# A change to a kernel

A Trainium2 kernel in raw Bass. Each change is traced through the code before it is run; then its result is given, and at the end why.

## The inputs

From the reference program:

~~~python
D_MODEL = 1024
BATCH = 1
SEQ = 256
DEPTH = 1
EPS = 1e-6
GDN_HEADS = 4
GDN_DK = 128
GDN_DV = 128
CONV_K = 4
CHUNK = 64
SWA_HEADS = 8
SWA_DH = 64
DILATED_BRANCHES = ((128, 1), (512, 4), (2048, 16))
SWA_BLOCK = 128
REL_BUCKETS = 32
REL_MAX_DIST = 2048
N_EXPERTS = 32
TOP_K = 4
D_FF = D_MODEL
SWIGLU_LIMIT = 7.0
SWIGLU_ALPHA = 1.702
MOE_BLOCK = 256
IN_WIDTHS = (GDN_HEADS * GDN_DK, GDN_HEADS * GDN_DK, GDN_HEADS * GDN_DV, GDN_HEADS * GDN_DV,
             GDN_HEADS, GDN_HEADS, SWA_HEADS * SWA_DH, SWA_HEADS * SWA_DH, SWA_HEADS * SWA_DH)
IN_DIM = sum(IN_WIDTHS)
CONV_DIM = 2 * GDN_HEADS * GDN_DK + GDN_HEADS * GDN_DV
MIX_WIDTH = GDN_HEADS * GDN_DV + SWA_HEADS * SWA_DH
kernel_name = 'hymba_gdn_dilated_swa_moe'
_drawn_inputs = setup_inputs
def setup_inputs(seed: int = 0) -> dict:
    key = jax.random.key(seed)
    ks = jax.random.split(key, 18)
    f32 = jnp.float32
    L = DEPTH
    nrm = jax.random.normal
    dt = jnp.exp(jax.random.uniform(ks[5], (L, GDN_HEADS), f32, math.log(1e-3), math.log(1e-1)))
    return {
        'x': nrm(ks[0], (BATCH, SEQ, D_MODEL), f32),
        'norm1_w': 1.0 + 0.05 * nrm(ks[1], (L, D_MODEL), f32),
        'w_in': nrm(ks[2], (L, D_MODEL, IN_DIM), f32) * D_MODEL ** -0.5,
        'conv_w': nrm(ks[3], (L, CONV_K, CONV_DIM), f32) * CONV_K ** -0.5,
        'a_log': jnp.log(jax.random.uniform(ks[4], (L, GDN_HEADS), f32, 1.0, 16.0)),
        'dt_bias': dt + jnp.log(-jnp.expm1(-dt)),
        'gdn_norm_w': 1.0 + 0.05 * nrm(ks[6], (L, GDN_DV), f32),
        'q_norm_w': 1.0 + 0.05 * nrm(ks[7], (L, SWA_DH), f32),
        'k_norm_w': 1.0 + 0.05 * nrm(ks[8], (L, SWA_DH), f32),
        'rel_bias': 0.5 * nrm(ks[9], (REL_BUCKETS, SWA_HEADS), f32),
        'w_out': nrm(ks[10], (L, MIX_WIDTH, D_MODEL), f32) * MIX_WIDTH ** -0.5,
        'norm2_w': 1.0 + 0.05 * nrm(ks[11], (L, D_MODEL), f32),
        'w_router': nrm(ks[12], (L, D_MODEL, N_EXPERTS), f32) * D_MODEL ** -0.5,
        'b_router': 0.01 * nrm(ks[13], (L, N_EXPERTS), f32),
        'w_gate_up': nrm(ks[14], (L, N_EXPERTS, D_MODEL, 2 * D_FF), f32) * D_MODEL ** -0.5,
        'b_gate_up': 0.01 * nrm(ks[15], (L, N_EXPERTS, 2 * D_FF), f32),
        'w_down': nrm(ks[16], (L, N_EXPERTS, D_FF, D_MODEL), f32) * D_FF ** -0.5,
        'b_down': 0.01 * nrm(ks[17], (L, N_EXPERTS, D_MODEL), f32),
    }
def setup_inputs(seed=0):
    import zlib
    import numpy as np
    out = dict(_drawn_inputs(seed))
    spreads = {}
    factors = {'k_norm_w': 4.171, 'b_gate_up': 8.0, 'b_down': 8.0}
    for name, (base, spread) in spreads.items():
        noise = np.random.default_rng([zlib.crc32(name.encode()), seed]).standard_normal(out[name].shape)
        drawn = base * np.exp(spread * noise) if base else spread * noise
        out[name] = __import__('jax').numpy.asarray(drawn.astype(out[name].dtype))
    for name, factor in factors.items():
        out[name] = (out[name] * factor).astype(out[name].dtype)
    return out
~~~

## The kernel

This version passes the check below. Parts that the changes do not touch are left out, as marked.

~~~python
import math
from contextlib import ExitStack
import concourse.bass as bass
import numpy as np
from concourse import mybir
ALU = mybir.AluOpType
ACT = mybir.ActivationFunctionType
AX_X = mybir.AxisListType.X
F32 = mybir.dt.float32
I32 = mybir.dt.int32
U32 = mybir.dt.uint32
P = 128
EPS = 1e-6
HG, DK = 4, 128
# ... lines 15 to 18 left out
N_EXP, TOP_K = 32, 4
LIMIT, ALPHA = 7.0, 1.702
FINE_BLOCKS = 10
LATE_BLOCKS, LAST_ORDER = 20, 24
TABLE_BLOCK = 12
SLOTS = 64
# ... lines 25 to 66 left out
GDN_SEQ = [(t, s) for kind, t, s in ORDER if kind == "gdn"]
# ... lines 68 to 71 left out
class Tally:
    def __init__(self, eng, sem):
        self.eng, self.sem, self.n = eng, sem, 0
    def mark(self, ins):
        ins.then_inc(self.sem, 1)
        self.n += 1
    def step(self, ins):
        self.mark(ins)
        self.eng.wait_ge(self.sem, self.n)
def hybrid_layer(nc, x, norm1_w, w_in, conv_w, a_log, dt_bias, gdn_norm_w, q_norm_w, k_norm_w,
                 rel_bias, w_out, norm2_w, w_router, b_router, w_gate_up, b_gate_up, w_down,
                 b_down, dist_table, out):
    S, D = x.shape[1], x.shape[2]
    T = S // P
    KT = D // P
# ... lines 87 to 89 left out
    MAXB = N_EXP + (S * TOP_K - N_EXP) // SLOTS + 1
# ... lines 91 to 93 left out
    with ExitStack() as ctx:
        def sb(name, shape, dt=F32):
            return ctx.enter_context(nc.sbuf_tensor(name, shape, dt))
        def sem(name):
            return ctx.enter_context(nc.semaphore(name))
        SLOT = 2048
# ... lines 100 to 112 left out
        qkT = sb("qkT", [P, 2, HS // 2, S])
# ... lines 114 to 121 left out
        ones = sb("ones", [P, P])
        ucum = sb("ucum", [P, P])
        ustr = sb("ustr", [P, P])
        m_in, m_out, m_tri = (gate[:, 1, P * i:P * (i + 1)] for i in range(3))
        iota_p = sb("iota_p", [P, P])
# ... lines 127 to 134 left out
        rows_sel = sb("rows_sel", [P, P])
        nrows = rows_sel[0:2 * KT, :]
        w12 = sb("w12", [P, 2 * KT])
        w2p = sb("w2p", [P, KT])
        nrm = sb("nrm", [P, 8, 32])
# ... lines 140 to 142 left out
        win_at = sb("win_at", [1, MAXB], I32)
# ... lines 144 to 153 left out
        MAT = [dict(N=mats[:, 3 * t + 0], L=mats[:, 3 * t + 1], A=mats[:, 3 * t + 2],
                    D=zpm[:, 3 * t + 0], E=zpm[:, 3 * t + 1], F=zpm[:, 3 * t + 2],
# ... lines 156 to 158 left out
        fdist = pt[0:HS, 0, 0:TW]
        dtab = pt[0:REL_BUCKETS + 1, 1, 0:TW]
        wout = store[:, REST + 4 * SLOT:REST + 8 * SLOT].rearrange("p (k n) -> p k n", n=D)
# ... lines 162 to 175 stand in the diff
        GB = qk[:, 2, 256 + T * MAXB:256 + 2 * T * MAXB].rearrange("p (t b) -> p t b", t=T)
        r3 = qk[:, 3]
        tables = store[0:N_EXP, REST - 1024:REST - 512]
        top = [r3[:, 16 * t:16 * t + 8] for t in range(T)]
# ... lines 180 to 184 left out
        rm = [RM[:, t, 0:N_EXP] for t in range(T)]
        gates = [GB[:, t, 0:N_EXP] for t in range(T)]
        share = [r3[:, 320 + 32 * t:352 + 32 * t] for t in range(T)]
# ... lines 188 to 191 left out
        more, end, beg, cnt, extra_at = (col[0:N_EXP, c:c + 1] for c in (24, 25, 26, 27, 28))
        minus_one = col[0:N_EXP, 3:4]
        within, beyond = (tables[:, 192 + P * i:192 + P * (i + 1)] for i in range(2))
        win_of, jump = r3[:, 448:480], r3[:, 480:512]
        at = [left[t][:, 0:N_EXP] for t in range(T)]
        pos4 = nrm[:, 7, 8:16]
        bank = [ctx.enter_context(nc.psum_tensor(f"bank{i}", [P, 512], F32)) for i in range(8)]
        swa_s = [bank[5], bank[6]]
        fd_dram = nc.dram_tensor("bias_by_distance", [HS, P, TW], F32, kind="Internal").ap()
        ld_x = [sem(f"ld_x{t}") for t in range(T)]
        ld_nrows, ld_w2p, ld_ba, ld_small, ld_rel = (
            sem(n) for n in ("ld_nrows", "ld_w2p", "ld_ba", "ld_small", "ld_rel"))
        ld_win = [sem(f"ld_win{i}") for i in range(4)]
        ld_first = sem("ld_first")
# ... lines 206 to 212 stand in the diff
        w12_psum, w12_ready, wr_ready = sem("w12_psum"), sem("w12_ready"), sem("wr_ready")
        x_sq, diag_ready, xT_psum, xnT_ready = sem("x_sq"), sem("diag_ready"), sem("xT_psum"), sem("xnT_ready")
        dist_psum, dist_ready, cw_ready = (sem(n) for n in ("dist_psum", "dist_ready", "cw_ready"))
        z_psum, z_evac, ba_psum = sem("z_psum"), sem("z_evac"), sem("ba_psum")
        ba_fold = sem("ba_fold")
        dec_dve, dec_act, g_ready, ug_ready = sem("dec_dve"), sem("dec_act"), sem("g_ready"), sem("ug_ready")
        gc_psum, gcrow_psum, gap_ready, e_ready = (
            sem(n) for n in ("gc_psum", "gcrow_psum", "gap_ready", "e_ready"))
        swa_sq, swa_ss, swa_root, swa_normed = sem("swa_sq"), sem("swa_ss"), sem("swa_root"), sem("swa_normed")
        qkT_psum = sem("qkT_psum")
        conv_ready, silu_ready, gsilu = sem("conv_ready"), sem("silu_ready"), sem("gsilu")
        l2_sq, l2_psum, l2_root, l2_done = sem("l2_sq"), sem("l2_psum"), sem("l2_root"), sem("l2_done")
        gdn_psum, gdn_dve, gdn_act = sem("gdn_psum"), sem("gdn_dve"), sem("gdn_act")
        s_psum, s_max, p_exp, p_ready, pt_psum, pt_ready, o_psum, o_ready = (
            sem(n) for n in ("s_psum", "s_max", "p_exp", "p_ready", "pt_psum", "pt_ready", "o_psum", "o_ready"))
        h_psum, h_ready, h_sq, h_rstd, hn_ready, hT_psum, hT_left, hT_right = (
            sem(n) for n in ("h_psum", "h_ready", "h_sq", "h_rstd", "hn_ready", "hT_psum", "hT_left", "hT_right"))
        lg_psum, lg_max, lg_exp, mask_ready, gates_ready, gT_psum, gT_ready = (
            sem(n) for n in ("lg_psum", "lg_max", "lg_exp", "mask_ready", "gates_ready", "gT_psum", "gT_ready"))
        cnt_psum, nb_ready, end_psum, rank_psum, rt_psum, rt_ready, tab_psum, tab_ready = (
            sem(n) for n in ("cnt_psum", "nb_ready", "end_psum", "rank_psum", "rt_psum", "rt_ready", "tab_psum",
                             "tab_ready"))
        w_used = sem("w_used")
        wgu_used, wdn_used = sem("wgu_used"), sem("wdn_used")
        g_min, sig_ready, act_ready, actT_psum, actT_ready = (
            sem(n) for n in ("g_min", "sig_ready", "act_ready", "actT_psum", "actT_ready"))
# ... lines 239 to 244 stand in the diff
            sem(n) for n in ("counts_ready", "off_psum", "win_ready", "pad_ready", "chosen_ready", "ch_psum",
                             "held", "xs_ready"))
        up_step, out_left, out_right, st_right = (sem(n) for n in ("up_step", "out_left", "out_right", "st_right"))
        block = ctx.enter_context(nc.Block())
# ... lines 249 to 255 stand in the diff
            if slot < 4:
                return slot * SLOT + odd * 4 * SLOT
            if slot < 8:
                return REST + (slot - 4) * SLOT + odd * 8 * SLOT
            return REST + (slot - 4) * SLOT
        def piece(j):
            at = slot_at(2 * (j % 4))
            return store[:, at:at + 2 * SLOT].rearrange("p (k n) -> p k n", n=512)
        def heads(ap, h=HG):
            return ap.rearrange("p (h n) -> p h n", h=h)
        def wide(cols, n):
            return cols.unsqueeze(2).to_broadcast([cols.shape[0], cols.shape[1], n])
        def each_head(mask):
            return mask.unsqueeze(1).to_broadcast([P, HG, P])
        def h_rows(t, k):
            return hn[:, t, k * P:(k + 1) * P]
# ... lines 272 to 288 left out
        def _(sp):
# ... lines 290 to 296 left out
            for j, c0 in enumerate(PIECES):
# ... lines 298 to 302 left out
                if j == 3:
                    sp.wait_ge(dist_ready, 1)
                    sp.dma_start(fd_dram, fdist.unsqueeze(1).to_broadcast([HS, P, TW])).then_inc(st_dist, 16)
# ... lines 306 to 310 left out
            for i in (3, 0, 1, 2):
                sp.wait_ge(z_psum, 2 * (3 if i == 3 else 4 + i) + 3)
                sp.dma_start(tile_dst(i), expert_tile(slice(0, 1), i)).then_inc(ld_tile[i], 16)
            sp.wait_ge(ld_tile[2], 16)
            sp.dma_start(tile_dst(2, 1), expert_tile(slice(1, 2), 2)).then_inc(ld_tile[2], 16)
            sp.dma_start(extra[:, D:], expert_tile(slice(1, 2), 4)[:, D:]).then_inc(ld_extra, 16)
# ... lines 317 to 319 left out
            sp.dma_start(side[:, 0:SLOT], expert_tile(slice(1, 2), 3)[:, 0:SLOT]).then_inc(ld_side, 16)
            sp.wait_ge(o_psum, 6)
            sp.wait_ge(gdn_dve, DVE_DONE[1, 12])
            sp.dma_start(tile_dst(1, 1), expert_tile(slice(1, 2), 1)).then_inc(ld_tile[1], 16)
# ... lines 324 to 326 left out
            for c in range(2):
                rows = slice(2 * N_EXP + N_EXP * c, 3 * N_EXP + N_EXP * c)
                sp.dma_start(bdn[rows, :], b_down[0][:, c * 512:(c + 1) * 512]).then_inc(ld_moe, 16)
            sp.wait_ge(pt_psum, 6)
            sp.wait_ge(gdn_dve, DVE_DONE[1, "N"])
            sp.dma_start(side[:, SLOT:], expert_tile(slice(1, 2), 3)[:, SLOT:]).then_inc(ld_tile[3], 16)
            sp.wait_ge(gdn_psum, PE_DONE[1, 13])
            sp.dma_start(tile_dst(0, 1), expert_tile(slice(1, 2), 0)).then_inc(ld_tile[0], 16)
            sp.dma_start(extra[:, 0:D], expert_tile(slice(1, 2), 4)[:, 0:D]).then_inc(ld_extra, 16)
            sp.wait_ge(w_used, 1)
            sp.dma_start(tile_dst(5), expert_tile(slice(0, 1), 5)).then_inc(ld_tile[5], 16)
            sp.wait_ge(h_psum, 2 * T)
            sp.dma_start(tile_dst(4), expert_tile(slice(0, 1), 4)).then_inc(ld_tile[4], 16)
            def expert_of(b):
                return sp.value_load(nbl[0:1, bass.ds(b, 1)], min_val=0, max_val=N_EXP - 1)
            def load_down(m, e, off):
                for hf in range(2):
                    sp.wait_ge(wdn_used, 2 * m + (2 * off + hf - 1))
                    sp.dma_start(tile_dst(4 + hf), expert_tile(bass.ds(e, 1), 4 + hf)).then_inc(ld_tile[4 + hf], 16)
            def load_early(m):
                for i in range(4):
                    sp.wait_ge(wgu_used, 4 * m + i - 3)
                    sp.wait_ge(ld_tile[i], 16 * m + 16)
                    sp.dma_start(tile_dst(i, (m + 1) % 2), expert_tile(slice(m + 1, m + 2), i)).then_inc(ld_tile[i], 16)
                for hf in range(2):
# ... lines 352 to 354 left out
                    sp.wait_ge(wdn_used, 2 * m if hf else 1)
                    sp.dma_start(tile_dst(4 + hf), expert_tile(slice(e, e + 1), 4 + hf)).then_inc(ld_tile[4 + hf], 16)
            def load_block(m, e, e_next, down_at, whole, off=0, tiled=None):
                odd = sp.value_load(parity[0:1, bass.ds(m + (off + 1), 1)], min_val=0, max_val=1)
                for half in range(2):
                    if half == down_at:
                        load_down(m, e, off)
                    if whole:
                        sp.wait_ge(wgu_used, 4 * m + (4 * off + 2 * half - 2))
# ... lines 364 to 367 left out
                    for i in (2 * half, 2 * half + 1):
                        sp.wait_ge(wgu_used, 4 * m + (4 * off + i - 3))
# ... lines 370 to 392 left out
            load_block(five_less, expert_of(five_less + 1), expert_of(three_less), 0, False, off=1, tiled=FINE_BLOCKS)
            load_block(four_less, expert_of(three_less), e_two_less, 0, False, off=1, tiled=FINE_BLOCKS + 1)
            load_block(three_less, e_two_less, e_last, 2, False, off=1, tiled=FINE_BLOCKS + 2)
            odd = sp.value_load(parity[0:1, bass.ds(three_less + 1, 1)], min_val=0, max_val=1)
# ... lines 397 to 404 stand in the diff
                sp.dma_start(out[0, t * P:(t + 1) * P, 0:512], hx[:, t, 0:512]).then_inc(st_out, 16)
            sp.wait_ge(st_out, 16 * T)
            sp.wait_ge(st_right, 16 * T)
        @block.gpsimd
        def _(pool):
# ... lines 410 to 446 left out
            for u in range(2 * T):
                pool.wait_ge(z_evac, evacuated(u + 7))
                if u < 2:
                    pool.wait_ge(l2_psum, u + 1)
# ... lines 451 to 457 stand in the diff
            act.dma_start(nrows[0:KT, :], norm1_w.rearrange("a (k p) -> (a k) p", p=P)).then_inc(ld_nrows, 16)
            act.dma_start(nrows[KT:2 * KT, :], norm2_w.rearrange("a (k p) -> (a k) p", p=P)).then_inc(ld_nrows, 16)
            act.dma_start(rel[0:REL_BUCKETS, :], rel_bias).then_inc(ld_rel, 16)
# ... lines 461 to 479 left out
            for dst, src in small:
                act.dma_start(dst, src).then_inc(ld_small, 16)
# ... lines 482 to 484 left out
            def evac(u):
                act.wait_ge(z_psum, {1: 1, 0: 2}.get(u, u + 1))
# ... lines 487 to 590 left out
            for kind, a, s in ORDER:
# ... lines 592 to 602 left out
                elif kind == "gdn":
# ... lines 604 to 611 left out
                    elif s in ACT_STAGES:
                        act.wait_ge(gdn_psum, PE_DONE[a, s])
                        dst = {3: "E", 4: "N", 5: "E", 7: "N", 8: "E", 9: "N"}[s]
# ... lines 615 to 639 left out
            def gated(b):
                act.wait_ge(g_min, b + 1)
                act.activation(sg, gt, ACT.Sigmoid, scale=ALPHA).then_inc(sig_ready, 1)
            def evacuate(b):
                act.wait_ge(SGT_psum, b + 1)
                act.copy(SGT, bank[7][:, 0:S]).then_inc(SGT_ready, 1)
            def window(b):
                at8 = act.value_load(win_at[0:1, bass.ds(b, 1)], min_val=0, max_val=KT * S * TOP_K)
                act.wait_ge(wgu_used, 4 * b)
                act.copy(xgT.rearrange("p (i h s) -> p i h s", i=4, h=2),
                         flow[:, bass.ds(at8, KT * SLOTS)].rearrange("p (s h i) -> p i h s", h=2, i=4)
                         ).then_inc(xgT_ready, 1)
            def output(b, src, dst=yb):
                act.wait_ge(wdn_used, 2 * b + 2)
                act.copy(dst, src[:]).then_inc(y_ready, 1)
            def expert_block(b):
                gated(b)
# ... lines 657 to 665 stand in the diff
                    act.wait_ge(xs_ready, 2 * pair + (2 * i + 2))
# ... lines 667 to 672 stand in the diff
            act.wait_ge(rt_psum, 1)
            for t in range(T):
                Tally(act, gT_ready).mark(act.copy(gT[t], bank[6][:, t * P:(t + 1) * P]))
            Tally(act, rmT_ready).mark(act.copy(rmT, bank[6][0:N_EXP, S:2 * S].rearrange("e (t n) -> e t n", t=T)))
            expert_block(TABLE_BLOCK)
# ... lines 678 to 686 left out
            act.copy(SGT_last, bank[6][:, 0:S]).then_inc(SGT_ready, 1)
# ... lines 688 to 695 left out
        def _(dve):
# ... lines 697 to 734 left out
            def convolve(u):
                dve.wait_ge(z_evac, evacuated(u))
                pair = (CONV_AT[u], CONV_AT[u] + 1)
# ... lines 738 to 771 left out
            for t in range(T):
                dve.wait_ge(gcrow_psum, t + 1)
                for h in range(HG):
# ... lines 775 to 779 left out
                    last = dve.scalar_tensor_tensor(out=MAT[t]["A"][:, c], in0=row, scalar=gd[:, 5, t, h:h + 1],
# ... lines 781 to 795 left out
            sr = Tally(dve, S_ready)
            def h_add(t):
                for hf in range(2):
                    dve.wait_ge(h_psum, 2 * t + hf + 1)
# ... lines 800 to 804 left out
            def router(t):
                dve.wait_ge(h_sq, t + 1)
                hrr.step(dve.reciprocal(nrm[:, 1, 2 + t:3 + t], nrm[:, 1, t:t + 1]))
                dve.wait_ge(lg_psum, t + 1)
# ... lines 809 to 815 left out
                st.mark(dve.tensor_scalar(gone[t], left[t][:, 0:N_EXP], 1e38, -ABSENT, ALU.is_gt, ALU.mult))
                lm.step(dve.tensor_scalar(nrm[:, 7, t:t + 1], top[t][:, 0:1], -1.0, None, ALU.mult))
            def place(t):
# ... lines 819 to 825 stand in the diff
                st.step(dve.reduce_sum(nrm[:, 7, 2 + t:3 + t], share[t], AX_X))
                st.step(dve.reciprocal(nrm[:, 7, 4 + t:5 + t], nrm[:, 7, 2 + t:3 + t]))
                st.mark(dve.tensor_scalar(gates[t], share[t], nrm[:, 7, 4 + t:5 + t], None, ALU.mult))
            n_exp = 0
            for kind, a, s in ORDER:
                if kind == "z":
                    if 8 <= a <= 10:
                        u = a - 8
                        dve.wait_ge(swa_sq, u + 1)
                        ss.mark(dve.reduce_sum(nrm[:, 2, 8 * u:8 * u + 8], heads(sc[:, u % 2], HS), AX_X))
# ... lines 836 to 879 left out
                        st.step(dve.tensor_copy(m["D"], X[:]))
# ... lines 881 to 885 left out
                        st.step(dve.tensor_copy(m["D"], Y[:]))
# ... lines 887 to 892 left out
                        gdn.mark(dve.tensor_copy(m["D"], Y[:]))
                    elif s == "K":
                        st.step(dve.tensor_tensor(heads(m["I"]), heads(Y[:]), wide(gd[:, 10, t], P), ALU.mult))
# ... lines 896 to 903 left out
                            st.mark(dve.tensor_tensor(heads(m["I"]), heads(Y[:]), wide(gd[:, 8, t], P), ALU.mult))
# ... lines 905 to 910 left out
                            gdn.mark(dve.tensor_copy(m["D"], X[:]))
                        else:
                            st.step(dve.tensor_tensor(heads(m["F"]), heads(Y[:]), wide(gd[:, 7, t], P), ALU.mult))
                            gdn.mark(dve.tensor_tensor(m["D"], X[:], m["F"], ALU.add))
# ... lines 915 to 921 left out
                        st.step(dve.tensor_tensor(heads(m["D"]), heads(m["D"]), wide(nrm[:, 6, 4 * t:4 * t + 4], P),
                                                  ALU.mult))
                        gdn.mark(dve.tensor_tensor(m["D"], m["D"], gate[:, t], ALU.mult))
# ... lines 925 to 962 left out
            dve.tensor_copy(oh_cur, oh4[:, 0:1].to_broadcast([P, SLOTS])).then_inc(oh_ready, 1)
            st.mark(dve.memset(minus_one, -1.0))
            h_add(1)
# ... lines 966 to 1000 stand in the diff
                    st.step(dve.tensor_scalar(pos4, pos4, -float(P), None, ALU.add))
                both(lambda t: dve.tensor_scalar(chosen[t], iota_p[:], pos4[:, 4 * t:4 * t + 1], None, ALU.is_equal))
                for k in range(1, TOP_K):
                    for t in range(T):
                        ins = dve.scalar_tensor_tensor(out=chosen[t], in0=iota_p[:],
                                                       scalar=pos4[:, 4 * t + k:4 * t + k + 1], in1=chosen[t],
                                                       op0=ALU.is_equal, op1=ALU.add)
                        if k == TOP_K - 1:
                            cr.mark(ins)
                        elif t:
                            st.step(ins)
                        else:
                            st.mark(ins)
            xs = Tally(dve, xs_ready)
            hold, hd = (up, sg), Tally(dve, held)
            def sorted_half(chunk, half):
                at = KT * P * chunk
                return flow[:, at:at + KT * P].rearrange("p (s k) -> p k s", k=KT)[:, 4 * half:4 * half + 4]
            def sorted_rows(chunk):
                for half in range(2):
                    dve.wait_ge(ch_psum, 16 if chunk == 7 else 2 * chunk + half + 1)
                    src, w2 = heads(bank[6 - half][:]), wide(w2p[:, 4 * half:4 * half + 4], P)
                    if chunk == 6:
                        hd.mark(dve.tensor_tensor(heads(hold[half]), src, w2, ALU.mult))
# ... lines 1025 to 1031 stand in the diff
                                            iota_p[:, 0:SLOTS].unsqueeze(1).to_broadcast([P, 2, SLOTS]),
                                            RM[:, t, bass.ds(b, 1)], GB[:, t, bass.ds(b, 1)],
                                            ALU.is_equal, ALU.mult)
                ins.then_inc(SG_ready, 1)
                if beside is not None:
                    beside()
                dve.wait_ge(wgu_used, 4 * b + 4)
                dve.tensor_scalar(gt, bank[4][:], LIMIT, None, ALU.min).then_inc(g_min, 1)
                dve.tensor_scalar(up, bank[5][:], LIMIT, -LIMIT, ALU.min, ALU.max).then_inc(up_step, 1)
                dve.wait_ge(up_step, 2 * b + 1)
                dve.wait_ge(g_min, b + 1)
                dve.scalar_tensor_tensor(out=up, in0=up, scalar=1.0, in1=gt, op0=ALU.add,
                                         op1=ALU.mult).then_inc(up_step, 1)
                if not last:
                    dve.tensor_copy(oh_cur, oh4[:, bass.ds(b + 1, 1)].to_broadcast([P, SLOTS])
                                    ).then_inc(oh_ready, 1)
                dve.wait_ge(up_step, 2 * b + 2)
                dve.wait_ge(sig_ready, b + 1)
                dve.tensor_tensor(gt.rearrange("q (c r) -> q r c", c=4), up.rearrange("q (r c) -> q r c", c=4),
                                  sg.rearrange("q (r c) -> q r c", c=4), ALU.mult).then_inc(act_ready, 1)
                dve.wait_ge(actT_psum, b + 1)
# ... lines 1053 to 1060 stand in the diff
            for half in range(2):
                xs.mark(dve.tensor_copy(sorted_half(6, half), heads(hold[half])))
            dve.wait_ge(xs_ready, 16)
            with dve.Fori(FINE_BLOCKS, TABLE_BLOCK) as b:
# ... lines 1065 to 1113 left out
        def _(pe):
# ... lines 1115 to 1148 left out
            def unit(u, ks=range(KT), cs=(0, 1)):
                if ks[0] or cs[0]:
                    dst = bank[z_bank(u)]
                elif u in LATE_UNITS:
                    take_shared(("z", u, None))
                    dst = bank[z_bank(u)]
                else:
                    dst = ring_bank(u)
# ... lines 1157 to 1229 left out
            def project(i, ks):
                t, hf = divmod(i, 2)
                for k in ks:
                    lhsT = mix_gdn[:, k] if k < HG else mix_swa[:, k - HG]
                    last = mm(bank[H_BANK[i]][:], lhsT[:, t * P:(t + 1) * P],
                              wout[:, k, hf * 512:(hf + 1) * 512], start=k == HG, stop=k == HG - 1)
                return last
            def add_residual(t, hf):
                mm(bank[2 * t + hf][:], ident[:], hx[:, t, 512 * hf:512 * (hf + 1)], start=True, stop=False,
                   skip_group_check=True)
            def add_mixture(t):
                pe.wait_ge(gT_ready, t + 1)
                for hf in range(2):
                    rows = slice(2 * N_EXP + N_EXP * hf, 3 * N_EXP + N_EXP * hf)
                    mm(bank[2 * t + hf][:], gT[t][rows, :], bdn[rows, :], start=False, stop=False,
                       skip_group_check=True)
# ... lines 1246 to 1264 left out
            def ranks(t):
                pe.wait_ge(mask_ready, t + 1)
                ins = mm(bank[7][:, 32 * t:32 * t + N_EXP], ustr[:], mask[t], start=t == 0, stop=True,
                         skip_group_check=True)
                if t == 0:
                    ins = mm(bank[7][:, 32:64], ones[:], mask[0], start=False, stop=False, skip_group_check=True)
# ... lines 1271 to 1279 stand in the diff
                    halved = ("y", a, None) in ORDER
                    if kind == "y":
                        unit(a, range(KT // 2))
# ... lines 1283 to 1299 left out
                if kind == "f":
                    pe.wait_ge(swa_normed, a + 1)
                    dst = ring_bank(f"f{a}")
# ... lines 1303 to 1326 left out
                if kind == "gdn":
                    t, m = a, MAT[a]
                    X, Y, Z = bank[2 * t], bank[2 * t + 1], bank[4]
                    at = GDN_SEQ.index((t, s))
                    before = [q for q in GDN_SEQ[:at] if q[0] == t]
                    if before:
                        pe.wait_ge(gdn_dve, DVE_DONE[before[-1]])
                        if ACT_DONE[before[-1]]:
                            pe.wait_ge(gdn_act, ACT_DONE[before[-1]])
# ... lines 1336 to 1338 left out
                    def product(dst, lhsT, rhs, start=True, stop=True):
                        for h in range(HG):
                            c = slice(h * P, (h + 1) * P)
                            last = mm(dst[:, c], lhsT(h) if callable(lhsT) else lhsT[:, c],
                                      rhs(h) if callable(rhs) else rhs[:, c], start=start, stop=stop)
                        return last
                    def flip(dst, src):
                        for h in range(HG):
                            c = slice(h * P, (h + 1) * P)
                            last = tp(dst[:, c], src(h) if callable(src) else src[:, c], ident[:])
# ... lines 1349 to 1398 left out
                if kind == "S":
# ... lines 1400 to 1402 left out
                    for i in range(2 if g >= 2 else 4):
                        r = i % 2
                        pair, qt0, n = (g - 2, 1, S) if g >= 2 else (2 * g + i // 2, 0, P)
# ... lines 1406 to 1444 left out
            for t in range(T):
                ins = mm(bank[3][0:N_EXP, 0:1], mask[t], ones[:, 0:1], start=t == 0, stop=t == T - 1)
            Tally(pe, cnt_psum).mark(ins)
            add_residual(0, 1)
# ... lines 1449 to 1461 stand in the diff
                    pe.wait_ge(chosen_ready, T * c + T)
                if isinstance(c, int) and c == 7:
                    pe.wait_ge(held, half + 1)
                elif not isinstance(c, int) or c:
                    pe.wait_ge(xs_ready, 2 * c + (half - 1))
                for i in range(4):
                    for t in range(T):
                        ins = mm(bank[6 - half][:, i * P:(i + 1) * P], h_rows(t, 4 * half + i), chosen[t],
                                 start=t == 0, stop=t == T - 1)
                ins.then_inc(ch_psum, 1)
            def combine(final=False, ts=range(T)):
                turned, y = (SGT_last, yb_last) if final else (SGT, yb)
                for t in ts:
                    for hf in range(2):
                        last = mm(bank[2 * t + hf][:], turned[SLOTS * hf:SLOTS * (hf + 1), t * P:(t + 1) * P],
                                  y[SLOTS * hf:SLOTS * (hf + 1), :], start=False, stop=False,
                                  skip_group_check=True)
                        if final:
                            last.then_inc(acc_done, 1)
# ... lines 1481 to 1503 left out
            def block_tables():
                pe.wait_ge(tab_ready, 7)
                for t in range(T):
                    c = slice(t * MAXB, (t + 1) * MAXB)
                    mm(bank[6][:, c], rmT[:, t], oh, start=True, stop=False)
                    mm(bank[6][:, c], ones[0:N_EXP, :], ohr, start=False, stop=True)
                    mm(bank[6][:, 128 + t * MAXB:128 + (t + 1) * MAXB], gT[t][0:N_EXP, :], oh,
                       start=True, stop=True)
# ... lines 1512 to 1519 stand in the diff
                for c, (dst, hf, c0) in enumerate(order):
                    mm(dst[SLOTS * hf:SLOTS * (hf + 1), :], oh_cur[N_EXP * c:N_EXP * (c + 1), :],
                       bgu[N_EXP * c:N_EXP * (c + 1), :], start=True, stop=False)
                for k in range(KT):
                    if k % 4 == 0:
                        pe.wait_ge(ld_tile[k // 2], 16 * (b + 1))
                    elif k % 4 == 2 and not whole:
# ... lines 1527 to 1537 stand in the diff
                    if k in beside:
                        beside[k]()
            def turn_gates(b, dst=bank[7]):
# ... lines 1541 to 1544 left out
            def turn_act(b):
                pe.wait_ge(act_ready, b + 1)
                for c in range(4):
# ... lines 1548 to 1560 stand in the diff
                last = last_at is not None
                dst, turned = (bank[5], actT_last) if last else (bank[7], actT)
                at = last_at if last else slot_at(8)
                early = isinstance(b, int) and b < 2
                if early and (b, half) == (1, 0):
                    pe.wait_ge(ld_extra, 32)
# ... lines 1567 to 1574 stand in the diff
                    c = (f % 4) * P + (f // 4) * SLOTS
                    for hf in range(2):
                        ins = mm(dst[SLOTS * hf:SLOTS * (hf + 1), :], turned[:, c:c + SLOTS],
# ... lines 1578 to 1592 stand in the diff
            def expert_block(b, odd, chunk=None):
                gate_up(b, odd)
                pe.wait_ge(y_ready, b)
                combine()
                rest(b, chunk)
            def later_block(b, odd, tiled=None):
                gate_up(b, odd, whole=tiled is None, tiled=tiled)
                pe.wait_ge(y_ready, b)
                combine()
                rest(b)
            def table_block(b, odd):
                turn_tables()
                gate_up(b, odd, whole=True, beside={1: later_blocks, 3: block_rows, 5: block_tables})
                pe.wait_ge(y_ready, b)
# ... lines 1607 to 1610 left out
            def last_two(b, odd):
                gate_up(b, odd, tiled=FINE_BLOCKS + 2)
                pe.wait_ge(y_ready, b)
                combine()
                turns(b)
                gate_up(b + 1, 1 - odd, tiled=FINE_BLOCKS + 3)
                down(b, 0)
# ... lines 1618 to 1637 stand in the diff
            expert_block(FINE_BLOCKS - 2, 0, 5)
            expert_block(FINE_BLOCKS - 1, 1, 6)
            with pe.Fori(FINE_BLOCKS // 2, TABLE_BLOCK // 2) as pair:
                later_block(2 * pair, 0)
# ... lines 1642 to 1677 left out
~~~

## The check

Each version is built for the chip and then run in the instruction-level simulator with its race detector on. The run must end, and the outputs must be finite and agree with the reference within bounds. A version can fail by a data race, a semaphore race, a deadlock, NaN or inf, wrong values, a read of memory that it has not written, or a refusal by the build. The simulator fills memory that was never written with NaN and refuses most reads of bytes that still belong to an earlier tile. The race detector takes semaphore waits and drains, with what follows from them, as order. Queue order serves between TensorE's matmuls and transposes, except in the row-tile case below; on another engine it does not order a compute instruction's write after an earlier compute instruction's read, whatever the distance. It also counts as data races, when nothing orders them, two engines on one PSUM bank and 32-partition quadrant, reads included; two matmuls from different row tiles of one tiling mode into one bank and quadrant; and two Pool instructions in which different Q7 cores both read or both write the same 16 partitions, the cores being counted from each operand's start partition. A wait on an engine's compute instruction covers its earlier compute instructions. Most reads of SBUF or PSUM bytes last written under another tensor's name are refused, padding included.

## Change 1, to the kernel above

~~~diff
--- before.py
+++ after.py
@@ -162,14 +162,15 @@
         bgu = store[:, REST - 512:REST]
         cv = flow[:, 2 * T * D + 2 * SLOT:].rearrange("p (m n) -> p m n", n=512)
         pad, xgT, gt, up, sg, actT = (cv[:, m] for m in range(6))
+        xgT_second = pad
         qk = qkT[:].rearrange("p a b s -> p (a b s)").rearrange("p (m n) -> p m n", n=512)
         actT_last, SGT_last, yb_last = pad, xgT[:, 0:S], sg
         yb = qk[:, 0]
         wr = yb[:, 0:KT * N_EXP].rearrange("p (k e) -> p k e", e=N_EXP)
         bdn = store[:, REST - 1024:REST - 512]
         SGT = qk[:, 1, 0:S]
-        SEL = qk[:, 1, S:S + T * SLOTS].rearrange("p (t s) -> p t s", t=T)
-        chosen = [qk[:, 1, S:S + P], rows_sel[:]]
+        SEL = [qk[:, 1, S:S + P], rows_sel[:]]
+        chosen = SEL
         oh_cur = qk[:, 1, S + T * SLOTS:S + T * SLOTS + SLOTS]
         SG = qk[:, 2, 0:T * 2 * SLOTS].rearrange("p (t s) -> p t s", t=T)
         RM = qk[:, 2, 256:256 + T * MAXB].rearrange("p (t b) -> p t b", t=T)
@@ -206,7 +207,7 @@
         ld_wout, ld_wr, ld_moe = sem("ld_wout"), sem("ld_wr"), sem("ld_moe")
         ld_tile = [sem(f"ld_tile{i}") for i in range(6)]
         ld_extra, ld_side = sem("ld_extra"), sem("ld_side")
-        ld_end = [sem(f"ld_end{i}") for i in range(3)]
+        ld_end = [sem(f"ld_end{i}") for i in range(4)]
         st_dist, ld_bias, st_out = sem("st_dist"), sem("ld_bias"), sem("st_out")
         consts, rel_one = sem("consts"), sem("rel_one")
         dve_step, act_step, pool_step = sem("dve_step"), sem("act_step"), sem("pool_step")
@@ -239,6 +240,7 @@
         nbl_psum, rmT_ready, gT_made = sem("nbl_psum"), sem("rmT_ready"), sem("gT_made")
         S_ready, SG_ready, oh_ready, SGT_psum, SGT_ready = (
             sem(n) for n in ("S_ready", "SG_ready", "oh_ready", "SGT_psum", "SGT_ready"))
+        first_ready = sem("first_ready")
         xgT_psum, xgT_ready, y_ready, acc_done, out_ready = (
             sem(n) for n in ("xgT_psum", "xgT_ready", "y_ready", "acc_done", "out_ready"))
         counts_ready, off_psum, win_ready, pad_ready, chosen_ready, ch_psum, held, xs_ready = (
@@ -249,7 +251,7 @@
         win = w_in[0].rearrange("(k p) n -> p k n", p=P)
         PIECES = [512, 0, 1024, C_SWA, C_SWA + 512, C_SWA + 1024, C_GATE]
         CONV_AT = {1: 4, 2: 6, 3: 0, 4: 2, 5: 8, 6: 10}
-        H_BANK, TURN_BANK = [1, 0, 5, 6], [1, 0, 2, 3]
+        H_BANK, TURN_BANK, FIRST_BANK = [1, 0, 5, 6], [1, 0, 2, 3], [6, 2]
         L2_SQ = [sc[:, 0], sc[:, 1], a1m[:, 2], a1m[:, 3]]
         L2_BANK = [2, 3, 0, 1]
         def slot_at(slot, odd=0):
@@ -397,8 +399,8 @@
             dst, src = [tile_dst(i, odd) for i in range(2)], [expert_tile(bass.ds(e_last, 1), 4 + i) for i in range(2)]
             sp.wait_ge(wgu_used, 4 * three_less + 6)
             sp.dma_start(dst[0], src[0]).then_inc(ld_end[0], 16)
-            for i in range(2):
-                c = slice(i * SLOT, (i + 1) * SLOT)
+            for i, (f, n) in enumerate(((0, 2), (2, 1), (3, 1))):
+                c = slice(f * D, (f + n) * D)
                 sp.dma_start(dst[1][:, c], src[1][:, c]).then_inc(ld_end[1 + i], 16)
             for t in range(T):
                 sp.wait_ge(out_left, t + 1)
@@ -451,7 +453,7 @@
                 else:
                     pool.wait_ge(swa_ss, u - 1)
                 sq.mark(pool.tensor_tensor(sc[:, u % 2], zswa[:, u], zswa[:, u], ALU.mult))
-            pool.wait_ge(lg_psum, T)
+            pool.wait_ge(wgu_used, 8)
             Tally(pool, pad_ready).mark(pool.memset(pad, 0.0))
         @block.scalar
         def _(act):
@@ -657,9 +659,16 @@
                 evacuate(b)
                 window(b + 1)
                 output(b, bank[7])
-            act.wait_ge(pad_ready, 1)
+            gated(0)
+            evacuate(0)
+            output(0, bank[7])
+            gated(1)
+            evacuate(1)
             act.wait_ge(win_ready, 1)
-            with act.Fori(0, FINE_BLOCKS // 2) as pair:
+            act.wait_ge(xs_ready, 4)
+            window(2)
+            output(1, bank[7])
+            with act.Fori(1, FINE_BLOCKS // 2) as pair:
                 for i in range(2):
                     gated(2 * pair + i)
                     evacuate(2 * pair + i)
@@ -667,6 +676,7 @@
                     window(2 * pair + (i + 1))
                     output(2 * pair + i, bank[7])
             act.wait_ge(xs_ready, 16)
+            act.wait_ge(pad_ready, 1)
             with act.Fori(FINE_BLOCKS, TABLE_BLOCK) as b:
                 expert_block(b)
             act.wait_ge(gT_psum, 1)
@@ -819,7 +829,9 @@
                 dve.wait_ge(rank_psum, t + 1)
                 st.step(dve.scalar_tensor_tensor(out=rm[t], in0=bank[7][:, 32 * t:32 * t + N_EXP], scalar=ABSENT,
                                                  in1=gone[t], op0=ALU.add, op1=ALU.add))
-                sr.mark(dve.tensor_scalar(SEL[:, t, :], iota_p[:, 0:SLOTS], rm[t][:, 0:1], None, ALU.is_equal))
+                sr.mark(dve.tensor_tensor(SEL[t].rearrange("p (b s) -> p b s", b=2),
+                                          iota_p[:, 0:SLOTS].unsqueeze(1).to_broadcast([P, 2, SLOTS]),
+                                          wide(rm[t][:, 0:2], SLOTS), ALU.is_equal))
             def shares(t):
                 dve.wait_ge(lg_exp, t + 1)
                 st.step(dve.tensor_tensor(share[t], ex[t], mask[t], ALU.mult))
@@ -966,35 +978,41 @@
             h_right(1)
             router(1)
             place(1)
-            w2_wide = w2p[:].rearrange("p (h i) -> p i h", i=4).unsqueeze(3).to_broadcast([P, 4, 2, SLOTS])
-            def turned_rows():
-                return dve.tensor_tensor(xgT.rearrange("p (i h s) -> p i h s", i=4, h=2),
-                                         bank[6][:].rearrange("p (i h s) -> p i h s", i=4, h=2), w2_wide, ALU.mult)
-            dve.wait_ge(cnt_psum, 1)
-            st.step(dve.tensor_copy(cnt, bank[3][0:N_EXP, 0:1]))
-            st.step(dve.tensor_scalar(within, ones[0:N_EXP, :], cnt, float(SLOTS), ALU.mult, ALU.min))
-            Tally(dve, counts_ready).mark(dve.scalar_tensor_tensor(out=beyond, in0=ones[0:N_EXP, :], scalar=cnt,
-                                                                   in1=within, op0=ALU.mult, op1=ALU.subtract))
+            fr = Tally(dve, first_ready), Tally(dve, xgT_ready)
+            def turned_rows(b, half):
+                dve.wait_ge(xgT_psum, half + 1)
+                fr[half].mark(dve.tensor_tensor((xgT_second if b else xgT).rearrange("p (i h s) -> p i h s", i=4, h=2)[:, :, half],
+                                                heads(bank[FIRST_BANK[half]][:])[:, :, SLOTS * b:SLOTS * (b + 1)],
+                                                wide(w2p[:, 4 * half:4 * half + 4], SLOTS), ALU.mult))
             dve.wait_ge(ld_w2p, 16)
-            dve.wait_ge(xgT_psum, 1)
-            turned_rows().then_inc(xgT_ready, 1)
+            for half in range(2):
+                turned_rows(0, half)
             shares(1)
-            dve.wait_ge(off_psum, 1)
-            Tally(dve, win_ready).mark(dve.tensor_scalar(win_at[0:1, 0:N_EXP], bank[7][0:1, 96:96 + N_EXP], float(KT),
-                                                         None, ALU.mult))
-            st.step(dve.tensor_copy(win_of, bank[7][:, 96:96 + N_EXP]))
-            st.step(dve.scalar_tensor_tensor(out=jump, in0=bank[7][:, 128:128 + N_EXP], scalar=-float(SLOTS),
-                                             in1=win_of, op0=ALU.add, op1=ALU.subtract))
+            def counts():
+                for half in range(2):
+                    turned_rows(1, half)
+                dve.wait_ge(cnt_psum, 1)
+                st.step(dve.tensor_copy(cnt, bank[3][0:N_EXP, 0:1]))
+                st.step(dve.tensor_scalar(within, ones[0:N_EXP, :], cnt, float(SLOTS), ALU.mult, ALU.min))
+                Tally(dve, counts_ready).mark(dve.scalar_tensor_tensor(out=beyond, in0=ones[0:N_EXP, :], scalar=cnt,
+                                                                       in1=within, op0=ALU.mult, op1=ALU.subtract))
             def both(f):
                 st.mark(f(0))
                 st.step(f(1))
-            both(lambda t: dve.scalar_tensor_tensor(out=at[t], in0=rm[t], scalar=float(SLOTS), in1=jump,
-                                                    op0=ALU.is_ge, op1=ALU.mult))
-            both(lambda t: dve.tensor_tensor(at[t], at[t], rm[t], ALU.add))
-            both(lambda t: dve.scalar_tensor_tensor(out=at[t], in0=at[t], scalar=-1.0, in1=win_of, op0=ALU.mult,
-                                                    op1=ALU.subtract))
-            both(lambda t: dve.max(top[t], at[t]))
-            both(lambda t: dve.tensor_scalar(pos4[:, 4 * t:4 * t + 4], top[t][:, 0:4], -1.0, None, ALU.mult))
+            def positions():
+                dve.wait_ge(off_psum, 1)
+                Tally(dve, win_ready).mark(dve.tensor_scalar(win_at[0:1, 0:N_EXP], bank[6][0:1, 96:96 + N_EXP], float(KT),
+                                                             None, ALU.mult))
+                st.step(dve.tensor_copy(win_of, bank[6][:, 96:96 + N_EXP]))
+                st.step(dve.scalar_tensor_tensor(out=jump, in0=bank[6][:, 128:128 + N_EXP], scalar=-float(SLOTS),
+                                                 in1=win_of, op0=ALU.add, op1=ALU.subtract))
+                both(lambda t: dve.scalar_tensor_tensor(out=at[t], in0=rm[t], scalar=float(SLOTS), in1=jump,
+                                                        op0=ALU.is_ge, op1=ALU.mult))
+                both(lambda t: dve.tensor_tensor(at[t], at[t], rm[t], ALU.add))
+                both(lambda t: dve.scalar_tensor_tensor(out=at[t], in0=at[t], scalar=-1.0, in1=win_of, op0=ALU.mult,
+                                                        op1=ALU.subtract))
+                both(lambda t: dve.max(top[t], at[t]))
+                both(lambda t: dve.tensor_scalar(pos4[:, 4 * t:4 * t + 4], top[t][:, 0:4], -1.0, None, ALU.mult))
             cr = Tally(dve, chosen_ready)
             def choose(chunk):
                 if chunk:
@@ -1025,7 +1043,7 @@
                     else:
                         xs.mark(dve.tensor_tensor(sorted_half(chunk, half), src, w2, ALU.mult))
             def expert_block(b, last=False, chunk=None, beside=None):
-                if chunk is not None:
+                if chunk:
                     choose(chunk)
                 for t in range(T):
                     ins = dve.tensor_scalar(SG[:, t, :].rearrange("p (a s) -> p a s", a=2),
@@ -1053,8 +1071,14 @@
                 dve.tensor_copy(actT_last if last else actT, bank[4][:]).then_inc(actT_ready, 1)
                 if chunk is not None:
                     sorted_rows(chunk)
-            for b in range(FINE_BLOCKS):
-                expert_block(b, chunk={0: 0, 1: 1, 2: 2, 4: 3, 6: 4, 8: 5, 9: 6}.get(b))
+            expert_block(0, beside=counts)
+            positions()
+            choose(0)
+            expert_block(1, chunk=0)
+            choose(1)
+            sorted_rows(1)
+            for b in range(2, FINE_BLOCKS):
+                expert_block(b, chunk={2: 2, 4: 3, 6: 4, 8: 5, 9: 6}.get(b))
             choose(7)
             sorted_rows(7)
             dve.wait_ge(held, 2)
@@ -1271,9 +1295,9 @@
                 rk.mark(ins)
             def gather(t, ks=range(KT)):
                 for k in ks:
-                    c = (k % 4) * P + (k // 4) * SLOTS
-                    ins = mm(bank[6][:, c:c + SLOTS], h_rows(t, k), SEL[:, t, :], start=(t, k) == (0, 0),
-                             stop=t == T - 1, skip_group_check=True)
+                    c = (k % 4) * P
+                    ins = mm(bank[FIRST_BANK[k // 4]][:, c:c + P], h_rows(t, k), SEL[t],
+                             start=t == 0 and k % 4 == 0, stop=t == T - 1, skip_group_check=True)
                 return ins
             for kind, a, s in ORDER:
                 if kind in "yz":
@@ -1449,13 +1473,16 @@
             gather(0, range(5, KT))
             pe.wait_ge(hn_ready, T)
             pe.wait_ge(S_ready, T)
-            gather(1).then_inc(xgT_psum, 1)
+            for half in range(2):
+                gather(1, range(4 * half, 4 * half + 4)).then_inc(xgT_psum, 1)
             def offsets():
                 before = ustr[0:N_EXP, 0:N_EXP]
+                pe.wait_ge(first_ready, 2)
+                pe.wait_ge(xgT_ready, 2)
                 pe.wait_ge(counts_ready, 1)
-                mm(bank[7][:, 96:96 + 2 * N_EXP], within, ustr[0:N_EXP, 0:2 * N_EXP], start=True, stop=False,
+                mm(bank[6][:, 96:96 + 2 * N_EXP], within, ustr[0:N_EXP, 0:2 * N_EXP], start=True, stop=False,
                    skip_group_check=True)
-                Tally(pe, off_psum).mark(mm(bank[7][:, 128:128 + N_EXP], beyond, before, start=False, stop=True,
+                Tally(pe, off_psum).mark(mm(bank[6][:, 128:128 + N_EXP], beyond, before, start=False, stop=True,
                                             skip_group_check=True))
             def chunk_half(c, half):
                 if half == 0:
@@ -1512,8 +1539,9 @@
                 ins = mm(bank[6][:, 256:256 + MAXB], rep4[:], oh, start=True, stop=True)
                 Tally(pe, tab_psum).mark(ins)
             def gate_up(b, odd, whole=False, tiled=None, beside={}):
-                first = isinstance(b, int) and b == 0
-                if first:
+                early = isinstance(b, int) and b < 2
+                rows = xgT_second if early and b else xgT
+                if early and not b:
                     pe.wait_ge(ld_moe, 16 * 6)
                 pe.wait_ge(oh_ready, b + 1)
                 order = [(bank[4], 0, 0), (bank[4], 1, 512), (bank[5], 0, 1024), (bank[5], 1, 1536)]
@@ -1527,11 +1555,13 @@
                         pe.wait_ge(ld_tile[k // 2], 16 * tiled if tiled else 16 * (b + 1))
                     if k == 6 and isinstance(b, int) and b == 1:
                         pe.wait_ge(ld_side, 16)
-                    if k == 0:
+                    if early and k == 0:
+                        pe.wait_ge(first_ready, b + 1)
+                    elif k == (4 if early else 0):
                         pe.wait_ge(xgT_ready, b + 1)
                     c = (k % 4) * P + (k // 4) * SLOTS
                     for dst, hf, c0 in order:
-                        ins = mm(dst[SLOTS * hf:SLOTS * (hf + 1), :], xgT[:, c:c + SLOTS],
+                        ins = mm(dst[SLOTS * hf:SLOTS * (hf + 1), :], rows[:, c:c + SLOTS],
                                  store[:, slot_at(k, odd) + c0:slot_at(k, odd) + c0 + 512], start=False, stop=k == KT - 1)
                     if k % 2:
                         ins.then_inc(wgu_used, 1)
@@ -1548,13 +1578,12 @@
                     ins = tp(bank[4][:, c * P:(c + 1) * P], gt[:, c * P:(c + 1) * P], ident[:])
                 ins.then_inc(actT_psum, 1)
             def turns(b, chunk=None):
-                early = isinstance(b, int) and b == 0
                 turn_gates(b)
-                if chunk is not None and not early:
+                if chunk is not None:
                     chunk_half(chunk, 0)
                 turn_act(b)
                 if chunk is not None:
-                    chunk_half(chunk, 0 if early else 1)
+                    chunk_half(chunk, 1)
                 pe.wait_ge(actT_ready, b + 1)
                 pe.wait_ge(SGT_ready, b + 1)
             def down(b, half, last_at=None):
@@ -1567,8 +1596,8 @@
                 elif not last:
                     pe.wait_ge(ld_tile[4 + half], 16 * b if half == 0 and not early else 16 * (b + 1))
                 for f in range(4 * half, 4 * half + 4):
-                    if last and f in (0, 4, 6):
-                        pe.wait_ge(ld_end[max(0, f // 2 - 1)], 16)
+                    if last and f in (0, 4, 6, 7):
+                        pe.wait_ge(ld_end[(0, 4, 6, 7).index(f)], 16)
                     w = store[:, at + f * D:at + (f + 1) * D]
                     if early and (b, half) == (1, 0):
                         w = extra[:, f * D:(f + 1) * D]
@@ -1578,15 +1607,12 @@
                                  w[:, hf * 512:(hf + 1) * 512], start=f == 0, stop=f == KT - 1)
                 ins.then_inc(wdn_used, 1)
             def rest(b, chunk=None):
-                early = isinstance(chunk, int) and chunk == 0
                 turns(b, chunk)
                 down(b, 0)
-                if early:
-                    chunk_half(0, 1)
-                if isinstance(chunk, int) and chunk == 6:
-                    chunk_half(7, 0)
-                    chunk_half(7, 1)
-                    chunk = 7
+                if isinstance(chunk, int) and chunk in (0, 6):
+                    chunk += 1
+                    chunk_half(chunk, 0)
+                    chunk_half(chunk, 1)
                 down(b, 1)
                 if chunk is not None:
                     pe.wait_ge(xs_ready, 14 if isinstance(chunk, int) and chunk == 7 else 2 * chunk + 2)
@@ -1618,20 +1644,21 @@
                 turn_gates(b + 1, bank[6])
                 turn_act(b + 1)
                 down(b, 1)
-                pe.wait_ge(y_ready, b + 1)
-                combine(ts=(0,))
                 pe.wait_ge(actT_ready, b + 2)
                 down(b + 1, 0, last_at=slot_at(0, odd))
                 down(b + 1, 1, last_at=slot_at(0, odd))
-                combine(ts=(1,))
+                pe.wait_ge(y_ready, b + 1)
+                combine(ts=(0,))
                 pe.wait_ge(SGT_ready, b + 2)
                 pe.wait_ge(y_ready, b + 2)
-                combine(final=True)
-            gate_up(0, 0, beside={3: offsets})
+                combine(final=True, ts=(0,))
+                combine(ts=(1,))
+                combine(final=True, ts=(1,))
+            gate_up(0, 0, beside={5: offsets})
             for hf in range(2):
                 add_residual(1, hf)
-            rest(0, 0)
-            expert_block(1, 1, 1)
+            rest(0)
+            expert_block(1, 1, 0)
             with pe.Fori(1, FINE_BLOCKS // 2 - 1) as pair:
                 expert_block(2 * pair, 0, pair + 1)
                 expert_block(2 * pair + 1, 1)
~~~

### Trace

1. Hunks in order.
- Names: `xgT_second = pad`. `SEL` becomes a list, `qk[:, 1, 256:384]` and `rows_sel`, and `chosen` is that list.
- `ld_end` grows to 4, `first_ready` is new, and `FIRST_BANK = [6, 2]`.
- SP: the last down tile's second half loads in three pieces.
- Pool: the `pad` memset now waits on `wgu_used` 8.
- ACT: blocks 0 and 1 are peeled, the first window is `window(2)`, and `pad_ready` is waited later.
- DVE `place`: `SEL[t]` is 128 wide, covering experts 0 and 1.
- DVE main: `turned_rows(b, half)`, `counts`, `positions`, and a new order around blocks 0 and 1.
- PE: `gather` fills two banks, offsets go to bank 6, `gate_up` reads `rows`, and there are changes in `rest`, `turns`, the last combine and the `ld_end` indices.

2. `SEL` and `gather`. `wide(rm[t][:, 0:2], SLOTS)` is [128, 2, 64], the same as the iota broadcast and the output view. `rm[t]` is written by an `st.step`, so it is waited. `h_rows(t, k)` by `SEL[t]` gives [128, 128] at column `(k % 4) * P`, 512 columns per bank. `start` is true at k=0 (bank 6) and k=4 (bank 2) for t=0, once per bank, so no bits are cleared under a partial sum. The first part of `gather(0)` is in lines left out, so its place against the `TURN_BANK` use of bank 2 cannot be read; no finding rests on it.

3. Layout of the rows. `turned_rows` writes `(i h s)` at h = half, and `gate_up` reads column `(k % 4) * 128 + (k // 4) * 64`, which is i = k%4, h = k//4. They agree. The source slice `64*b : 64*b + 64` picks expert b. Unmatched slots are zero rows, finite.

4. Counts. `xgT_psum` goes 1, 2 and `turned_rows` waits on half+1. `first_ready` reaches 1 for b=0 and 2 for b=1; `xgT_ready` does the same, then ACT's `window(2)` makes it 3, and `gate_up(2)` waits on 3. Could ACT's increment meet PE's wait on 2 in place of DVE's? `window(2)` follows `act.wait_ge(xs_ready, 4)`, and DVE marks that after the second pair of turned rows, so it cannot.

5. Banks 6 and 2 after the gather. `offsets` runs beside k=5 of `gate_up(0)` and waits on `first_ready` 2, `xgT_ready` 2 and `counts_ready` 1. DVE has then finished with both banks, so the bank 6 write and later `add_residual(1, 0)` into bank 2 are ordered. Does that wait hang? DVE reaches `counts` before `dve.wait_ge(wgu_used, 4 * b + 4)`, so it does not. `positions` reads bank 6, and its `st.step` instructions come before `chosen_ready`, which PE waits on before `chunk_half(0, 0)`.

6. `pad`. DVE writes `xgT_second`, and PE reads it through `gate_up(1)`, whose last increment makes `wgu_used` 8. The memset waits for 8. `pad` starts at flow column 8192. `window(2)` reads 512 columns from eight times the offset of expert 2, about 64 rows, far below. Later windows come after `act.wait_ge(pad_ready, 1)` from the table loop on. Those in between lie below the last rows.

7. DVE neighbours at the moved code. `shares(1)` ends with
`st.mark(dve.tensor_scalar(gates[t], share[t], nrm[:, 7, 4 + t:5 + t], None, ALU.mult))`.
`mark` only increments; it does not wait. `gates[1]` is `GB[:, 1, 0:32]`. What followed in the old order? `st.step(dve.tensor_copy(win_of, ...))` and several more steps, whose waits on the same tally covered that mark before any block began.

8. What follows now? After `shares(1)` come only definitions and Tally objects: `counts`, `both`, `positions`, `cr`, `choose`, `xs`, `hold`, `hd`, `sorted_half`, `sorted_rows`, `expert_block`. None issues an instruction. The next call is `expert_block(0, beside=counts)`. `chunk` is None, so `if chunk:` skips `choose`. The loop over t issues at once
`ins = dve.tensor_scalar(SG[:, t, :]..., RM[:, t, bass.ds(b, 1)], GB[:, t, bass.ds(b, 1)], ...)`.
With t=0 it reads `GB[:, 0, 0]`, written by `shares(0)`, with steps of `router(1)` and `place(1)` assumed to lie between them, as printed. With t=1 it reads `GB[:, 1, 0]`, which the mark of step 7 wrote.

9. Does anything close that pair? The last wait before it is the reciprocal's `st.step` inside `shares(1)`, which precedes the gates write. `counts`, with its steps, is called as `beside()` only after both SG instructions. No drain is printed. The one instruction between is SG for t=0, which carries no wait. The Trainium skill's page "VectorE: DVE Perf Modes" says the drain does not make a same-engine read after write safe, and reports a [P, 1] scalar operand read stale when nothing waits. It also says one intervening operation hid this on the chip, but the check here takes waits and drains as order, and the kernel itself waits on `g_min` and `up_step` between its own neighbouring operations. The pair is unordered on every schedule.

10. Chunks. PE in block 1: `chunk_half(0, 0)`, `chunk_half(0, 1)`, down half 0, then chunk 1's halves with `xs_ready` waits of 1 and 2; DVE does `sorted_rows(0)`, `choose(1)`, `sorted_rows(1)`. `chunk` is then 1 and the wait is 4, which is reached. Chunks 6 and 7 keep their old form.

11. The end. Pieces (0,2), (2,1), (3,1) of width D cover 4 D, and f = 4, 6, 7 wait on `ld_end` 1, 2, 3. `combine(ts=(0,))` waits on `y_ready` b+1, the final ones on b+2 and `SGT_ready` b+2. `acc_done` still rises in the order t0 then t1. `down(b + 1)` writes bank 5, apart from bank 7, which holds block b's result for ACT.

12. Weighing. The counts, layouts and bank handovers printed are consistent. The hidden place of the early gather in bank 2 is a residual doubt of the same kind. The certain fault is the unwaited write of `gates[1]` in `shares(1)` followed by its read as a scalar operand in block 0's SG. The values in the simulator would likely be right, so the race detector should be what reports it, as a data race on the gate table in `qkT`.

Verdict before the run: it fails with a data race (chance of passing: 7 in 100).

### Result

The version failed with a data race.

~~~text
RaceCondition: Single-core race (core 0)
READ(qkT) without proper synchronization with prior op WRITE(qkT) which is DVE instruction #252, but this READ is only synchronized with DVE instructions through #251.
Prior Instruction I-2090 : DVE TensorScalarPtr wait:S[dve_step]>=118 out=[dt.float32@qkT_set+1424:[[2048, 128], [1, 32]]] in=[dt.float32@qkT_set+1888:[[2048, 128], [1, 32]], dt.float32@nrm_set+229:[[256, 128], [1, 1]]] op0=AluOpType.mult reverse0=False op1=AluOpType.bypass reverse1=False apply_transpose=False is_tensor_scalar_addr=False is_scalar_tensor_tensor=False is_tensor_tensor_scan=False negate_second_output=False  update:S[dve_step]++1
Current Instruction I-2092 : DVE TensorScalarPtr out=[dt.float32@qkT_set+1152:[[2048, 128], [1, 128]]] in=[dt.float32@iota_p_set:[[128, 128], [0, 2], [1, 64]], dt.float32@qkT_set+1328:[[2048, 128], [1, 1]], dt.float32@qkT_set+1424:[[2048, 128], [1, 1]]] op0=AluOpType.is_equal reverse0=False op1=AluOpType.mult reverse1=False apply_transpose=False is_tensor_scalar_addr=False is_scalar_tensor_tensor=False is_tensor_tensor_scan=False negate_second_output=False  update:S[SG_ready]++1
~~~

## Why change 1 failed

Another version passed the same check. Against the failing version:

~~~diff
--- before.py
+++ after.py
@@ -837,7 +837,7 @@
                 st.step(dve.tensor_tensor(share[t], ex[t], mask[t], ALU.mult))
                 st.step(dve.reduce_sum(nrm[:, 7, 2 + t:3 + t], share[t], AX_X))
                 st.step(dve.reciprocal(nrm[:, 7, 4 + t:5 + t], nrm[:, 7, 2 + t:3 + t]))
-                st.mark(dve.tensor_scalar(gates[t], share[t], nrm[:, 7, 4 + t:5 + t], None, ALU.mult))
+                st.step(dve.tensor_scalar(gates[t], share[t], nrm[:, 7, 4 + t:5 + t], None, ALU.mult))
             n_exp = 0
             for kind, a, s in ORDER:
                 if kind == "z":
~~~

The write reported is `gates[1]`. MAXB is 32 + 15 + 1 = 48, so `GB[:, 1]` starts at 1024 + 256 + 96 + 48 = 1424, the `qkT_set+1424` that I-2090 writes over 32 columns. It is the last line of `shares(1)` and only `st.mark`, which increments `dve_step` and does not wait.

The change moved `off_psum` and the `st.step` copies into `positions()`. After `shares(1)`, `expert_block(0, beside=counts)` comes next; `if chunk:` skips `choose`, and the two SG instructions issue at once. I-2092, the t=1 one (output 1152, rank scalar 1328), reads 1424 as its gate scalar, ordered only through DVE #251; the write is #252. `counts` runs after both.

In the passing kernel `st.step(dve.tensor_copy(win_of, ...))` and later steps waited on the same tally. The repair turns `mark` into `step`, so DVE waits for the gates write: a cure.

The deciding rule, that DVE queue order is not completion order for a read after a write, stands in the message and the Trainium skill. Harm on a chip is unclear: the skill's Vector page reports stale `[P, 1]` scalars with no wait, yet says one intervening DVE operation removes that, and one (likely the t=0 SG) lies between here. Not run on a chip.

The trace in hindsight. The forecast was right, and by the real cause. Steps 7 to 9 decided it: the trailing `st.mark` in `shares(1)`, no waiting instruction before the SG pair, and `counts` called too late. The message confirms the pair and the single instruction between. Step 2 left the early gather's bank 2 place open on left-out lines; step 8 assumed the place of `shares(0)`; step 6's "lie below the last rows" gives no bound, but the printed code has one, taking `ustr` as strictly upper triangular: `within` caps each expert at 64 rows, so `window(10)` starts at row 640 at most and ends by flow column 5632, below `pad` at 8192. The pass of the repaired version settles the first for the check, while nothing here settles the chip.

To carry over. When waiting instructions are moved away from behind a helper that ends in an increment without a wait, find the next same-engine reader of that helper's last write and check that a wait that covers this write, or an explicit drain, still stands between them.
